# A change to a kernel

A Trainium2 kernel in raw Bass for eight cores. Each change is traced through the code before it is run; then its result is given, and at the end why.

## The inputs

From the reference program:

~~~python
D_MODEL = 1024
BATCH = 1
SEQ = 512
DEPTH = 2
CHUNK = 64
EPS = 1e-6
N_A_LAYERS = DEPTH // 2
N_B_LAYERS = DEPTH - N_A_LAYERS
SSM_EXPAND = 2
D_INNER = SSM_EXPAND * D_MODEL
SSM_HEAD_DIM = 64
N_SSM_HEADS = D_INNER // SSM_HEAD_DIM
N_SSM_GROUPS = 8
HEADS_PER_GROUP = N_SSM_HEADS // N_SSM_GROUPS
D_STATE = 128
SSM_CONV = 4
D_CONV_CH = D_INNER + 2 * N_SSM_GROUPS * D_STATE
D_IN_PROJ = D_INNER + D_CONV_CH + N_SSM_HEADS
ATT_HEAD_DIM = 64
N_Q_HEADS = D_MODEL // ATT_HEAD_DIM
N_KV_HEADS = 4
Q_PER_KV = N_Q_HEADS // N_KV_HEADS
Q_DIM = N_Q_HEADS * ATT_HEAD_DIM
KV_DIM = N_KV_HEADS * ATT_HEAD_DIM
WINDOW = 128
WINDOW_CHUNKS = WINDOW // CHUNK
D_FF = 2816
FFN_CONV = 3
kernel_name = "yoco_mamba2_swa_sink_convffn"
~~~

The reference program's inputs, by name, type and shape, before any split over the cores:

~~~text
x: float32 [1, 512, 1024]
a_norm_pre: float32 [1, 1024]
a_in_proj: float32 [1, 1024, 6176]
a_conv_w: float32 [1, 4, 4096]
a_conv_b: float32 [1, 4096]
a_dt_bias: float32 [1, 32]
a_a_log: float32 [1, 32]
a_d_skip: float32 [1, 32]
a_gate_norm: float32 [1, 2048]
a_out_proj: float32 [1, 2048, 1024]
a_norm_post: float32 [1, 1024]
kv_norm: float32 [1024]
w_kv: float32 [1024, 512]
b_kv: float32 [512]
b_norm_pre: float32 [1, 1024]
w_q: float32 [1, 1024, 1024]
b_q: float32 [1, 1024]
sinks: float32 [1, 16]
w_o: float32 [1, 1024, 1024]
b_o: float32 [1, 1024]
b_norm_post: float32 [1, 1024]
f_norm_pre: float32 [2, 1024]
f_up: float32 [2, 1024, 5632]
f_conv_w: float32 [2, 3, 5632]
f_conv_b: float32 [2, 5632]
f_down: float32 [2, 2816, 1024]
f_norm_post: float32 [2, 1024]
~~~

## The kernel

This version passes the check below. Parts that the changes do not touch are left out, as marked.

~~~python
from contextlib import ExitStack
import numpy as np
import concourse.bass as bass
from concourse import mybir
from concourse.alu_op_type import AluOpType as ALU
F32, F32R = mybir.dt.float32, mybir.dt.float32r
ACT = mybir.ActivationFunctionType
AX_X = mybir.AxisListType.X
EXP_SET = "natural_log_exp_and_others"
P = 128
CORES = 8
DM, SEQ, EPS = 1024, 512, 1e-6
KT = DM // P
DI, NG, NH = 2048, 8, 32
HG = NH // NG
SC = 128
DFF = 2816
# ... lines 18 to 25 stand in the diff
NU = NV + 2
HALO = 4
NC_ = NU + HALO
W0, WC0, V0, Q0T = SEQ - NU, SEQ - NC_, SEQ - NV, SEQ - NQ
L2 = 3 * SC - W0
CS0 = 2 * SC - 1
NCS, CW = SEQ - CS0, W0 - CS0
OUT_K = DI // P
GROUP_SLABS = 6
N_IN = NG * GROUP_SLABS
# ... lines 36 to 46 left out
FIRST_BANKS = (2, 0, 1, 7, 4, 5)
# ... lines 48 to 53 left out
PLACES, _order = [], list(range(RING))
for _n in range(N_SLABS):
# ... lines 56 to 59 left out
    PLACES.append((_place, _held[-1] if _held else None, len(_held) + 1))
    _order.append(_place)
_cols, _n = {}, 0
for _name, _count in (("a_pre", KT), ("a_conv", 4 * 32), ("a_convb", 32), ("a_gate", OUT_K), ("a_post", KT),
                      ("kvn", KT), ("b_kv", 4), ("b_pre", KT), ("b_q", KT), ("b_o", KT), ("b_post", KT),
                      ("f_pre", 2 * KT), ("f_conv", 2 * 3 * 2 * FT), ("f_convb", 2 * 2 * FT), ("f_post", 2 * KT)):
# ... lines 66 to 73 stand in the diff
    def done(self, ins):
        ins.then_inc(self.sem, 1)
        self.n += 1
    def wait(self):
        self.eng.wait_ge(self.sem, self.n)
    def link(self, ins):
        self.done(ins)
        self.wait()
def mid(ap, n):
    p, f = ap.shape
    return ap.rearrange("p (o f) -> p o f", o=1).to_broadcast([p, n, f])
def col(k, name, i):
    return k.par[:, COL[name] + i:COL[name] + i + 1]
# ... lines 87 to 94 stand in the diff
            sp.wait_ge(k.slab_used, N_IN)
        sp.dma_start(k.raw[place], k.d_slabs[n * P:(n + 1) * P, :]).then_inc(k.raw_loaded[place], 16)
    def x_tiles(*tiles):
        for c in tiles:
            sp.dma_start(k.h[:, c, :], k.d_x[:, c, :]).then_inc(k.x_loaded[c], 16)
    sp.dma_start(k.wdt[:, :], k.d_wdt).then_inc(k.wdt_loaded, 16)
    sp.dma_start(k.par[:, :], k.d_par).then_inc(k.par_loaded, 16)
# ... lines 102 to 107 left out
    sp.dma_start(k.hpar[:, :], k.d_hpar).then_inc(k.small_loaded, 16)
    sp.dma_start(k.dtmask[:, :], k.d_dtmask).then_inc(k.small_loaded, 16)
    for half in range(2):
        rows = slice(64 * half, 64 * half + 64)
        sp.dma_start(k.dskip[rows, :], k.d_dskip[half:half + 1, :].to_broadcast([64, 16])).then_inc(k.small_loaded, 16)
    for n in range(3, U0):
        slab(n)
    sp.dma_start(k.nsink[:, :], k.d_sinks.to_broadcast([NQ, 16])).then_inc(k.late_loaded, 16)
    sp.dma_start(k.amask[:, :], k.d_amask).then_inc(k.late_loaded, 16)
    sp.dma_start(k.colmask[:, :], k.d_colmask.to_broadcast([P, NQ])).then_inc(k.late_loaded, 16)
    sp.dma_start(k.rows[:, :], k.d_rows.to_broadcast([OUT, DM])).then_inc(k.late_loaded, 16)
    for n in range(U0, N_SLABS):
        slab(n)
    for half in range(2):
        sp.wait_ge(k.final_done, half + 1)
        t = slice(half * 512, (half + 1) * 512)
        sp.dma_start(k.d_out[:, t], k.down[:, half, :]).then_inc(k.stored, 16)
    sp.wait_ge(k.stored, 32)
def pool_program(k, pool):
    pool.memset(k.ones[:, :], 1.0).then_inc(k.ones_set, 1)
# ... lines 128 to 130 left out
    pool.affine_select(out=k.tri[:, :], in_=k.ones[:, :], compare_op=ALU.is_ge, fill=0.0,
                       base=0, pattern=[[1, P]], channel_multiplier=-1).then_inc(k.consts_ready, 1)
    def add_squares(t, width):
        for c in range(1, KT):
            pool.wait_ge(k.bsq_done, 16 * t + KT + c + 1)
            if c > 1:
# ... lines 137 to 167 stand in the diff
    def weights(n, c, w=P):
        return k.raw[PLACES[n][0]][:, c * w:(c + 1) * w]
    def slab(n, bank, block):
        slab_ready(n)
        for c in range(KT):
            last = block(n, c, bank)
        last.then_inc(k.slab_used, 1)
    def first_slabs(jobs, parts_done, base, also=None, skew=0):
        for step in range(KT + skew * (len(jobs) - 1)):
# ... lines 177 to 180 left out
            for j, (n, bank, block) in enumerate(jobs):
# ... lines 182 to 187 left out
                if c == KT - 1:
                    last.then_inc(k.slab_used, 1)
    pe.wait_ge(k.ones_set, 1)
    pe.wait_ge(k.consts_ready, 2)
    def keep_clock(n, bank=7, at=0):
        for _ in range(n):
            last = pe.matmul(ps[:, bank, at:at + P], k.ones[:, :], k.ones[:, :], start=True, stop=True)
        return last
    def ssd_1(g):
        p = g % 2
        pe.wait_ge(k.xbc_done, g * 4 + 2)
        if g == 0:
            pe.wait_ge(k.z_scaled, 2)
            pe.wait_ge(k.xbc_scaled, 4)
# ... lines 202 to 217 left out
        pe.matmul(ps[:, 3, L2:NU], k.bt[p][:, 3 * SC:], k.ct[p][:, L2:NU], start=True, stop=True).then_inc(k.cb_ready, 1)
    def ssd_2(g):
        pe.wait_ge(k.btok_done, g + 1)
        pe.wait_ge(k.xtok_done, g * 4 + 4)
        pe.wait_ge(k.cbm_done, g + 1)
        for c in range(3):
            out = ps[:, 4, c * 256:(c + 1) * 256] if c < 2 else ps[:, 3, 0:256]
# ... lines 225 to 231 stand in the diff
                last = pe.matmul(ps[r, 5 + j, t], k.xdt[:, c, hh * 64:hh * 64 + 64],
                                 k.csb[g % 2][:, hh, CW + t.start:CW + t.stop], start=True, stop=True)
        last.then_inc(k.ydiag_ready, 1)
    def ssd_4(g):
        pe.wait_ge(k.state_done, g + 1)
        for j, bank in enumerate((7, 4)):
            for c, t in enumerate((slice(0, L2), slice(L2, NU))):
                last = pe.matmul(ps[:, bank, t], k.hst[:, c, j * P:(j + 1) * P], k.ct[g % 2][:, t], start=True, stop=True)
        last.then_inc(k.yoff_ready, 1)
    def ssd_5(g):
        pe.wait_ge(k.gsq_added, g + 1)
        pe.matmul(ps[:, 3, 0:NU], k.ones[:, :], k.gsq[0][:, :], start=True, stop=True).then_inc(k.gate_sums_ready, 1)
    def token_columns():
        pe.wait_ge(k.dtw_done, 1)
        for c in range(4):
            for i, src in enumerate((k.dt_, k.ncs, k.dtw)):
                last = pe.transpose(ps[:, 4, c * 96 + i * NH:c * 96 + (i + 1) * NH], src[:, c * SC:(c + 1) * SC], k.ident[0:NH, 0:NH])
        last.then_inc(k.tok_ready, 1)
    def in_proj_group(G):
        g = G - 1
        for j in range(GROUP_SLABS if G < NG else 2):
            n = G * GROUP_SLABS - 2 + j
            if n < GROUP_SLABS:
                slab(n, FIRST_BANKS[n], window)
                continue
            if G == 1 and j < 5:
                pe.wait_ge(k.xbc_scaled, j - 1)
            elif j < 3:
                pe.wait_ge(k.xbc_scaled, G * 4 + j - 2)
            elif j < 5:
                pe.wait_ge(k.z_scaled, G * 2 + j - 4)
            else:
                pe.wait_ge(k.xbc_scaled, G * 4 + 1)
# ... lines 265 to 293 left out
    for G in range(1, NG + 1):
# ... lines 295 to 299 left out
    def slab_rows(n, src, width, start=False, order=range(KT), free={}):
# ... lines 301 to 466 left out
    for ct in range(CT1):
        if ct >= 3:
            pe.wait_ge(k.u1_done, ct - 2)
        for i in range(4):
# ... lines 471 to 476 left out
            last.then_inc(k.slab_used, 1)
            if n == U1 + 1:
                sum_squares(k.h1sq_done, 3)
    def down_pair(p, ct):
        for e in range(2):
            last = pe.matmul(ps[OUT * e:OUT * e + OUT, 4 + ct, :], k.f1[:, 2 * p + e, :], weights(D1 + 2 * p + e, ct, 512),
                             start=(p == 0), stop=(p == FT // 2 - 1))
            if ct:
                last.then_inc(k.slab_used, 1)
# ... lines 486 to 503 left out
        if ct == 0:
            last.then_inc(k.down_ready, 1)
# ... lines 506 to 520 stand in the diff
        return act.activation(out, out, ACT.Exp, scale=-0.5)
    act.preload_act_table_set(EXP_SET)
# ... lines 523 to 529 stand in the diff
        act.activation(k.hs[:, c, 0, :], k.h[:, c, :], ACT.Copy, scale=col(k, "a_pre", c)).then_inc(k.hi_part_done, 1)
        if c >= 2:
# ... lines 532 to 545 stand in the diff
        act.activation(k.dte[:, :], k.dta[:, :], ACT.Exp, scale=-1.0).then_inc(k.dt_exp, 1)
        act.activation(k.aneg[:, :], k.hpar[:, 1:2], ACT.Exp).then_inc(k.dt_exp, 1)
        tap0(0, 1)
        act.wait_ge(k.dt_u, 1)
        own.link(act.activation(k.dtl[:, :], k.dtu[:, :], ACT.Ln))
        act.activation(k.dtr[:, :], k.dtl[:, :], ACT.Exp, scale=-1.0).then_inc(k.dt_exp, 1)
    def decay_sums():
        act.wait_ge(k.cs_done, 1)
        act.dma_start(k.d_cs, k.cs[:, :]).then_inc(k.cs_stored, 16)
        for c in range(4):
            t = slice(c * SC, (c + 1) * SC)
            act.activation(k.dtw[:, t], k.cs[:, t], ACT.Exp, scale=-1.0, bias=k.cs[:, (c + 1) * SC - 1:(c + 1) * SC]).then_inc(k.dt_exp, 1)
    def load_cs(g):
        if g >= 2:
            act.wait_ge(k.ydiag_ready, g - 1)
        rows = k.d_cs[g * HG:(g + 1) * HG, CS0:SEQ].rearrange("(o h) t -> o h t", o=1)
        act.dma_start(k.csb[g % 2][:, :, :], rows.to_broadcast([P, HG, NCS])).then_inc(k.cs_loaded[g % 2], 16)
    def tap0(G, i):
        tile = (G * 2, G * 2 + 1, G + 16, G + 24)[i]
        if G or i >= 2:
            act.wait_ge(k.xbc_done, G * 4 + i - 1)
        act.wait_ge(k.xbc_scaled, G * 4 + i + 1)
        src, dst = (k.xbc[1][:, HALO:NC_], k.cacc[1][:, 0:NU]) if i == 3 else (k.xbc[i % 2][:, :], k.cacc[i % 2][:, :])
        act.activation(dst, src, ACT.Identity, bias=col(k, "a_convb", tile), scale=col(k, "a_conv", 3 * 32 + tile)).then_inc(k.tap0_done, 1)
    def conv_silu(G, i):
# ... lines 571 to 575 left out
        act.activation(dst, k.cacc[1][:, 0:NU] if i == 3 else k.cacc[i % 2][:, :], ACT.Silu).then_inc(k.xbc_done, 1)
    def exps(g):
        act.wait_ge(k.cs_loaded[g % 2], 16 * (g // 2 + 1))
        if g >= 2:
            act.wait_ge(k.y_done, g * 2 - 2)
        for half in range(2):
            r = slice(64 * half, 64 * half + 64)
            src = k.csb[g % 2][r, :, :].rearrange("p (j e) t -> p e j t", e=2)[:, half, :, CW:NCS]
# ... lines 584 to 592 stand in the diff
            act.wait_ge(k.state_ready, g)
        act.activation(k.btok[:, :, :], ps[:, 7, 0:3 * SC].rearrange("p (c n) -> p c n", c=3), ACT.Copy).then_inc(k.btok_done, 1)
    def gate_copy(g):
# ... lines 596 to 598 left out
        act.activation(k.grstd[:, :], ps[:, 3, 0:NU], ACT.Copy).then_inc(k.gate_copied, 1)
    def gate_rstd(g):
        act.wait_ge(k.gate_copied, g + 1)
        rsqrt(k.grstd[:, :], k.grstd[:, :], scale=1.0 / (DI // NG)).then_inc(k.gate_rstd_done, 1)
    def y_squares(g):
        for j in range(2):
            act.wait_ge(k.y_done, g * 2 + j + 1)
            if j == 0 and g:
# ... lines 607 to 619 stand in the diff
            act.wait_ge(k.z_scaled, g * 2 + j + 1)
            act.activation(k.sz[:, j, :], k.sz[:, j, :], ACT.Silu).then_inc(k.z_done, 1)
        act.preload_act_table_set(EXP_SET)
# ... lines 623 to 626 left out
        if G < NG:
            load_cs(g + 1)
        if g == 0:
            b_tokens(0)
            tap0(1, 0)
            exps(0)
# ... lines 633 to 664 stand in the diff
    gate_copy(NG - 1)
    gate_rstd(NG - 1)
    def mix_squares(t, end, width):
        for m in range(KT):
            if m < KT - 1:
                act.wait_ge(k.mix_ready, (KT - 1) * t + m + 1)
            else:
                act.wait_ge(k.slab_used, end)
            act.activation(k.sqs[:, m, 0:width], ps[:, m, 0:width], ACT.Square).then_inc(k.bsq_done, 1)
        act.wait_ge(k.sq_summed, 2 * t + 1)
        rsqrt(k.rpost[:, 0:width], ps[:, 0, 256:256 + width]).then_inc(k.rstd_done, 1)
    def next_parts(t, name, off, dst, h0, width):
        for c in range(KT):
            act.wait_ge(k.h_done, KT * t + c + 1)
            act.activation(dst[:, c, :], k.h[:, c, h0:SEQ], ACT.Copy, scale=col(k, name, off + c)).then_inc(k.part_done, 1)
            act.activation(k.sqs[:, c, 0:width], k.h[:, c, h0:SEQ], ACT.Square).then_inc(k.bsq_done, 1)
        act.wait_ge(k.sq_summed, 2 * t + 2)
        rsqrt(k.rpre[:, 0:width], ps[:, 7, 0:width]).then_inc(k.rstd_done, 1)
    mix_squares(0, U0, NU)
    next_parts(0, "f_pre", 0, k.hs0, W0, NU)
    for p in range(FT):
# ... lines 686 to 689 left out
        for v in range(2):
            tile = p + v * FT
            act.activation(k.cv[q][:, v, :], k.u[q][:, v, 2:NU], ACT.Identity, bias=col(k, "f_convb", tile),
                           scale=col(k, "f_conv", 2 * 2 * FT + tile)).then_inc(k.ftap0_done, 1)
# ... lines 694 to 707 left out
    def exp_scores(u):
        act.wait_ge(k.nmax_done, u + 1)
        for i in range(4):
            act.activation(k.probs[u][:, i, :], k.probs[u][:, i, :], ACT.Exp, bias=k.nmax[u][:, i:i + 1],
                           scale=CH ** -0.5, accum_out=k.psum_[u][:, i:i + 1])
# ... lines 713 to 743 left out
    for ct in range(CT1):
# ... lines 745 to 748 left out
        for i in range(4):
            tile = 2 * ct + i % 2 + (i // 2) * FT
            last = act.activation(k.cv1[q][:, i, :], k.u1[q][:, i, 2:NQ], ACT.Identity,
                                  bias=col(k, "f_convb", 2 * FT + tile), scale=col(k, "f_conv", (3 + 2) * 2 * FT + tile))
# ... lines 753 to 756 left out
    def low_half(half):
        if half == 0:
            act.wait_ge(k.down_ready, 1)
        else:
            act.wait_ge(k.slab_used, N_SLABS)
        act.activation(k.lowd[:, half, :], ps[OUT:2 * OUT, 4 + half, :], ACT.Copy).then_inc(k.lowd_done, 1)
# ... lines 763 to 771 left out
def dve_program(k, dve):
    ps = k.ps
    own = Steps(dve, k.dve_own)
    dve.memset(k.eps[:, :], EPS).then_inc(k.eps_set, 1)
    dve.wait_ge(k.wdt_hi_done, 1)
    dve.tensor_tensor(k.wdt_lo[:, :], k.wdt[:, :], k.wdt_hi[:, :], ALU.subtract).then_inc(k.wdt_lo_done, 1)
    dve.wait_ge(k.par_loaded, 16)
    for c in range(KT):
        dve.wait_ge(k.hi_part_done, c + 1)
        dve.scalar_tensor_tensor(out=k.hs[:, c, 1, :], in0=k.h[:, c, :], scalar=col(k, "a_pre", c), in1=k.hs[:, c, 0, :],
                                 op0=ALU.mult, op1=ALU.subtract).then_inc(k.lo_part_done, 1)
        dve.wait_ge(k.sq_done, c + 1)
        if c == 0:
            dve.tensor_copy(k.acc[:, :], k.sq[0][:, :]).then_inc(k.sq_added, 1)
        else:
            dve.wait_ge(k.sq_added, c)
            dve.tensor_tensor(k.acc[:, :], k.acc[:, :], k.sq[c % 2][:, :], ALU.add).then_inc(k.sq_added, 1)
    dve.wait_ge(k.rstd_done, 1)
    def scale_xbc(G, i):
        dve.wait_ge(k.slab_used, G * GROUP_SLABS + i + 1)
        if G or i >= 2:
            dve.wait_ge(k.conv_done, G * 4 + i - 1)
            dve.wait_ge(k.tap0_done, G * 4 + i - 1)
        bank = (2, 0, 1, 2)[i] if G else FIRST_BANKS[i]
# ... lines 796 to 804 stand in the diff
        tile = (G * 2, G * 2 + 1, G + 16, G + 24)[i]
        acc, u = k.cacc[i % 2], k.xbc[i % 2]
        dve.wait_ge(k.xbc_scaled, G * 4 + i + 1)
        dve.wait_ge(k.tap0_done, G * 4 + i + 1)
        for s in (1, 2, 3):
            src, dst = (u[:, HALO - s:NC_ - s], acc[:, 0:NU]) if i == 3 else (u[:, 0:SEQ - s], acc[:, s:SEQ])
            ins = dve.scalar_tensor_tensor(out=dst, in0=src, scalar=col(k, "a_conv", (3 - s) * 32 + tile), in1=dst,
                                           op0=ALU.mult, op1=ALU.add)
            if s < 3:
                own.link(ins)
            else:
                ins.then_inc(k.conv_done, 1)
    def scale_z(g, j):
# ... lines 818 to 828 stand in the diff
        conv(0, 0)
        scale_xbc(0, 1)
        dve.wait_ge(k.dt_exp, 1)
        dve.tensor_scalar(k.dtu[:, :], k.dte[:, :], 1.0, None, ALU.add).then_inc(k.dt_u, 1)
        dve.wait_ge(k.dt_u, 1)
        own.link(dve.tensor_scalar(k.dta[:, :], k.dtu[:, :], -1.0, None, ALU.add))
        own.link(dve.tensor_tensor(k.dte[:, :], k.dte[:, :], k.dta[:, :], ALU.subtract))
    def decay_steps():
        dve.wait_ge(k.dt_exp, 3)
        own.link(dve.tensor_tensor(k.dte[:, :], k.dte[:, :], k.dtr[:, :], ALU.mult))
        own.link(dve.tensor_tensor(k.dte[:, :], k.dte[:, :], k.dtl[:, :], ALU.add))
        own.link(dve.scalar_tensor_tensor(out=k.dt_[:, :], in0=k.dtx[:, :], scalar=0.0, in1=k.dte[:, :], op0=ALU.max, op1=ALU.add))
        own.link(dve.tensor_tensor(k.dt_[:, :], k.dt_[:, :], k.dtmask[:, :], ALU.mult))
        own.link(dve.tensor_scalar(k.dta[:, :], k.dt_[:, :], k.aneg[:, :], -1.0, ALU.mult, ALU.mult))
        for c in range(4):
            t = slice(c * SC, (c + 1) * SC)
            own.done(dve.tensor_tensor_scan(out=k.cs[:, t], data0=k.ones[0:NH, :], data1=k.dta[:, t], initial=0.0,
                                            op0=ALU.mult, op1=ALU.add))
        own.wait()
        dve.tensor_scalar(k.ncs[:, :], k.cs[:, :], -1.0, None, ALU.mult).then_inc(k.cs_done, 1)
    def dt_columns():
        dve.wait_ge(k.dt_exp, 7)
        dve.wait_ge(k.cs_done, 1)
        dve.tensor_tensor(k.dtw[:, :], k.dtw[:, :], k.dt_[:, :], ALU.mult).then_inc(k.dtw_done, 1)
    def token_columns():
        dve.wait_ge(k.tok_ready, 1)
# ... lines 855 to 872 stand in the diff
        if g:
            dve.wait_ge(k.ydiag_ready, g)
        for j in range(2):
            dve.wait_ge(k.xtok_ready, g * 2 + j + 1)
            for dst, i, c0, n in ((k.xdt, 0, 2, 2), (k.xdd, 2, 0, 3)):
                h0 = g * HG + 2 * j
                w = tokv[:, c0:c0 + n, i, h0:h0 + 2].rearrange("p c (h o) -> p c h o", o=1)
                dve.tensor_tensor(dst[:, :, j * P:(j + 1) * P].rearrange("p c (h d) -> p c h d", h=2),
                                  ps[:, 5 + j, c0 * SC:(c0 + n) * SC].rearrange("p (c h d) -> p c h d", c=n, h=2),
# ... lines 882 to 890 stand in the diff
        if g:
            dve.wait_ge(k.yoff_ready, g)
        for c in (1, 2):
            w = k.dec[g % 2][:, :, c - 1:c].to_broadcast([P, HG, 64])
            before = ps[:, 4, 0:256] if c == 1 else k.hst[:, 0, :]
            own.link(dve.tensor_tensor(k.htmp[:, :].rearrange("p (h d) -> p h d", h=HG),
                                       before.rearrange("p (h d) -> p h d", h=HG), w, ALU.mult))
            added = ps[:, 4, 256:512] if c == 1 else ps[:, 3, 0:256]
            ins = dve.tensor_tensor(k.hst[:, c - 1, :], k.htmp[:, :], added, ALU.add)
# ... lines 900 to 903 left out
    def ssd_4(g):
        dve.wait_ge(k.ydiag_ready, g + 1)
        for j in range(2):
# ... lines 907 to 915 left out
            dve.tensor_tensor(k.yg[:, tile % 4, :], k.yt[j][:, :], k.sz[:, j, :], ALU.mult).then_inc(k.y_done, 1)
    def add_gate_squares(g):
        dve.wait_ge(k.gsq_done, g * 2 + 2)
        dve.tensor_tensor(k.gsq[0][:, :], k.gsq[0][:, :], k.gsq[1][:, :], ALU.add).then_inc(k.gsq_added, 1)
    def norm_y(g):
        dve.wait_ge(k.gate_rstd_done, g + 1)
# ... lines 922 to 932 stand in the diff
            dt_columns()
            scale_xbc(1, 0)
            token_columns()
        x_tokens(g)
        ssd_1(g)
# ... lines 938 to 946 stand in the diff
                scale_xbc(G, 0)
                conv(G, 0)
        ssd_3(g)
# ... lines 950 to 955 stand in the diff
            conv(G, 1)
            scale_xbc(G, 2)
            if g:
                add_gate_squares(g)
# ... lines 960 to 965 stand in the diff
    conv(0, 1)
    scale_xbc(0, 2)
# ... lines 968 to 970 left out
    for G in range(1, NG + 1):
# ... lines 972 to 974 left out
    def boundary(t, w_post, off, h0, width):
# ... lines 976 to 982 left out
        for c in range(KT):
            own.wait()
            dve.tensor_tensor(k.h[:, c, h0:SEQ], k.h[:, c, h0:SEQ], k.mix[:, c, 0:width], ALU.add).then_inc(k.h_done, 1)
# ... lines 986 to 989 left out
    def f_product(p):
# ... lines 991 to 993 left out
        dve.tensor_tensor(k.f0[:, p, :], k.cv[q][:, 0, :], k.cv[q][:, 1, :], ALU.mult).then_inc(k.f_prod_done, 1)
    for p in range(FT):
        q, b = p % 2, 2 * (p % 3)
        dve.wait_ge(k.slab_used, U0 + 2 * p + 2)
        dve.tensor_tensor(k.u[q][:, :, :], ps[:, b:b + 2, 0:NU], mid(k.rpre[:, 0:NU], 2), ALU.mult).then_inc(k.u_done, 1)
# ... lines 999 to 1001 left out
        for s in (1, 2):
            for v in range(2):
# ... lines 1004 to 1008 left out
                ins = dve.scalar_tensor_tensor(out=k.cv[q][:, v, :], in0=k.u[q][:, v, 2 - s:NU - s], scalar=w, in1=k.cv[q][:, v, :],
# ... lines 1010 to 1038 left out
        for i, bank in enumerate(SCORE_BANKS[u]):
# ... lines 1040 to 1045 left out
        own.link(dve.scalar_tensor_tensor(out=k.nmax[u][:, :], in0=k.rmax[u][:, :], scalar=-(CH ** -0.5), in1=sink, op0=ALU.mult, op1=ALU.min))
# ... lines 1047 to 1106 left out
    for ct in range(CT1):
# ... lines 1108 to 1115 left out
        for s in (1, 2):
            if s == 2:
                own.wait()
            for i in range(4):
                tile = 2 * ct + i % 2 + (i // 2) * FT
                ins = dve.scalar_tensor_tensor(out=k.cv1[q][:, i, :], in0=k.u1[q][:, i, 2 - s:NQ - s],
# ... lines 1122 to 1127 left out
    for half in range(2):
        dve.wait_ge(k.lowd_done, half + 1)
        dve.tensor_tensor(k.down[:, half, :], ps[0:OUT, 4 + half, :], k.lowd[:, half, :], ALU.add).then_inc(k.down_done, 1)
# ... lines 1131 to 1133 left out
    dve.tensor_tensor(k.ss[:, 2:3], k.ss[:, 0:1], k.ss[:, 1:2], ALU.add).then_inc(k.ss_added, 1)
    dve.wait_ge(k.residual_ready, 1)
    dve.wait_ge(k.rcol_done, 3)
    own.wait()
    for half in range(2):
        dve.scalar_tensor_tensor(out=k.down[:, half, :], in0=k.outw[:, half, :], scalar=k.rcol[:, 0:1], in1=ps[0:OUT, 6 + half, :],
                                 op0=ALU.mult, op1=ALU.add).then_inc(k.final_done, 1)
def trunk(nc, d_x, d_slabs, d_wdt, d_par, d_hpar, d_dskip, d_sinks, d_rows, d_dtmask, d_amask, d_colmask, d_out):
# ... lines 1142 to 1146 left out
    with ExitStack() as ctx:
        def sb(stack, name, shape, dt=F32):
            return stack.enter_context(nc.sbuf_tensor(name, shape, dt))
        def two(stack, name, shape, dt=F32):
            return [sb(stack, f"{name}{i}", shape, dt) for i in range(2)]
        k.h = sb(ctx, "h", [P, KT, SEQ])
        k.raw = [sb(ctx, f"raw{s}", [P, DM])[:, :] for s in range(RING)]
        k.par = sb(ctx, "par", [P, N_COLS])
        k.ones, k.ident, k.tri = (sb(ctx, x, [P, P]) for x in ("ones", "ident", "tri"))
        k.eps = sb(ctx, "eps", [P, 1])
        k.rpre = sb(ctx, "rpre", [P, SEQ])
        k.sq = two(ctx, "sq", [P, SEQ])
# ... lines 1159 to 1170 stand in the diff
                k.xdt, k.xdd = sb(s2, "xdt", [P, 2, 256]), sb(s2, "xdd", [P, 3, 256])
                k.cbm = sb(s2, "cbm", [P, NU])
                k.hst, k.htmp = sb(s2, "hst", [P, 2, 256]), sb(s2, "htmp", [P, 256])
                k.dec = two(s2, "dec", [P, HG, 2])
                k.tok = sb(s2, "tok", [P, 4 * 96])
                k.yt, k.yo = two(s2, "yt", [P, NU]), k.htmp[:, 0:NU]
                k.yg, k.grstd = sb(s2, "yg", [P, 4, NU]), sb(s2, "grstd", [P, NU])
                k.gsq = [k.sq[j][:, 0:NU] for j in range(2)]
                k.hpar, k.aneg = sb(s2, "hpar", [NH, 2]), sb(s2, "aneg", [NH, 1])
                k.dskip = sb(s2, "dskip", [P, OUT_K])
                with ExitStack() as s3:
                    k.wdt = sb(s3, "wdt", [P, KT * NH])
                    k.wdt_hi, k.wdt_lo = (sb(s3, x, [P, KT * NH], F32R) for x in ("wdt_hi", "wdt_lo"))
                    k.acc = sb(s3, "acc", [P, SEQ])
                    k.dtx, k.dta, k.dte, k.dtu, k.dt_, k.ncs, k.cs, k.dtmask = (
                        sb(s3, x, [NH, SEQ]) for x in ("dtx", "dta", "dte", "dtu", "dt_", "ncs", "cs", "dtmask"))
                    k.dtr, k.dtl, k.dtw = k.ncs, k.acc[0:NH, :], k.dtu
                with ExitStack() as s3:
                    k.yn = sb(s3, "yn", [P, OUT_K, NU])
            k.rows = sb(st, "rows", [OUT, DM])
            k.nsink, k.amask, k.colmask = sb(st, "nsink", [NQ, 16]), sb(st, "amask", [NQ, NV]), sb(st, "colmask", [P, NQ])
            k.rpost = sb(st, "rpost", [P, NU])
            k.raw += [sb(st, f"more{i}", [P, DM])[:, :] for i in range(MORE)]
            k.sqs, k.mix = sb(st, "sqs", [P, KT, NU]), sb(st, "mix", [P, KT, NU])
# ... lines 1195 to 1219 left out
        k.ps = ctx.enter_context(nc.psum_tensor("ps", [P, 8, 512], F32))
        def sems(*names):
# ... lines 1222 to 1229 stand in the diff
            "wdt_hi_done", "wdt_lo_done", "dt_ready", "dt_scaled", "dt_exp", "dt_u", "cs_done")
        k.dtw_done, k.tok_ready, k.tok_done, k.cs_stored = sems(
# ... lines 1232 to 1239 stand in the diff
            "yoff_ready", "y_done")
        k.gsq_done, k.gsq_added, k.gate_copied, k.gate_sums_ready, k.gate_rstd_done, k.yn_done = sems(
            "gsq_done", "gsq_added", "gate_copied", "gate_sums_ready", "gate_rstd_done", "yn_done")
        k.mix_ready, k.bsq_done, k.bsq_added, k.sq_summed, k.h_done, k.part_done, k.warmed = sems(
            "mix_ready", "bsq_done", "bsq_added", "sq_summed", "h_done", "part_done", "warmed")
        k.u_done, k.ftap0_done, k.fconv_done, k.fsilu_done, k.f_prod_done = sems(
            "u_done", "ftap0_done", "fconv_done", "fsilu_done", "f_prod_done")
        k.hq_done, k.kv_scaled, k.kv_done, k.vtok_ready, k.vtok_done, k.qz_zeroed, k.qz_done = sems(
            "hq_done", "kv_scaled", "kv_done", "vtok_ready", "vtok_done", "qz_zeroed", "qz_done")
        k.scores_ready, k.masked, k.nmax_done, k.exp_done, k.probs_done, k.pt_ready, k.pta_done = sems(
            "scores_ready", "masked", "nmax_done", "exp_done", "probs_done", "pt_ready", "pta_done")
        k.o_ready, k.o_done, k.half_ready, k.mixt_done, k.osq_done, k.sq1_summed, k.rcol_done = sems(
            "o_ready", "o_done", "half_ready", "mixt_done", "osq_done", "sq1_summed", "rcol_done")
        k.h1_done, k.hs1_done, k.h1sq_done, k.u1_done, k.f1tap0_done, k.conv1_done, k.f1silu_done, k.f1_prod_done = sems(
            "h1_done", "hs1_done", "h1sq_done", "u1_done", "f1tap0_done", "conv1_done", "f1silu_done", "f1_prod_done")
        k.down_ready, k.lowd_done, k.down_done, k.residual_ready, k.ss_done, k.ss_added, k.final_done = sems(
            "down_ready", "lowd_done", "down_done", "residual_ready", "ss_done", "ss_added", "final_done")
        k.raw_loaded = [ctx.enter_context(nc.semaphore(f"raw_loaded{s}")) for s in range(RING + MORE)]
        k.ptb_done = [ctx.enter_context(nc.semaphore(f"ptb_done{i}")) for i in range(2)]
        k.cs_loaded = [ctx.enter_context(nc.semaphore(f"cs_loaded{i}")) for i in range(2)]
        k.x_loaded = [ctx.enter_context(nc.semaphore(f"x_loaded{c}")) for c in range(KT)]
        block = ctx.enter_context(nc.Block())
        @block.sync
        def _(sp):
            sp_program(k, sp)
        @block.gpsimd
        def _(pool):
            pool_program(k, pool)
        @block.tensor
        def _(pe):
            pe_program(k, pe)
        @block.scalar
        def _(act):
            act_program(k, act)
        @block.vector
        def _(dve):
            dve_program(k, dve)
def kernel(**inputs):
# ... lines 1278 to 1286 left out
    xbc = DI // P
# ... lines 1288 to 1317 left out
    for core in range(CORES):
        first = (core + 1) * OUT - SEQ
# ... lines 1320 to 1323 left out
        own = {
            "x": padded[core * OUT:core * OUT + SEQ].T.reshape(KT, P, SEQ).transpose(1, 0, 2),
            "dtmask": np.broadcast_to(within.astype(np.float32), (NH, SEQ)),
            "amask": np.where(seen, np.float32(0), np.float32(-1e30)),
            "colmask": within[Q0T:].astype(np.float32)[None],
        }
        own = {n: np.ascontiguousarray(v) for n, v in own.items()} | arrays
# ... lines 1331 to 1338 left out
~~~

## The check

Each version is built for the chip and then run in the instruction-level simulator with its race detector on. The run must end, and the outputs must be finite and agree with the reference within bounds. A version can fail by a data race, a semaphore race, a deadlock, NaN or inf, wrong values, a read of memory that it has not written, or a refusal by the build. The simulator fills memory that was never written with NaN and refuses most reads of bytes that still belong to an earlier tile.

## Change 1, to the kernel above

~~~diff
--- before.py
+++ after.py
@@ -18,8 +18,10 @@
 FT = DFF // P
 CH = 64
 RING = 6
-MORE = 18
+MORE = 16
+HALVES = 5
 EARLY = 4
+POOL_LOWS = 6
 OUT = CH
 NQ = OUT + 2
 NV = 3 * CH
@@ -66,8 +68,12 @@
     _cols[_name] = _n
     _n += _count
 COL, N_COLS = _cols, _n
+def split_order(n):
+    return n // GROUP_SLABS * 3 + n % GROUP_SLABS if n < N_IN and n % GROUP_SLABS < 3 else None
 class Core:
-    pass
+    def lo_ready(self, n):
+        i = split_order(n)
+        return (self.lo_pool, i + 1) if i < POOL_LOWS else (self.lo_dve, i - POOL_LOWS + 1)
 class Steps:
     def __init__(self, eng, sem):
         self.eng, self.sem, self.n = eng, sem, 0
@@ -87,8 +93,8 @@
 def sp_program(k, sp):
     def slab(n):
         place, before, _ = PLACES[n]
-        if before is not None and before < N_IN:
-            sp.wait_ge(k.lo_pool, before + 1)
+        if before is not None and split_order(before) is not None:
+            sp.wait_ge(*k.lo_ready(before))
         elif before is not None:
             sp.wait_ge(k.slab_used, before + 1)
         elif n == MORE0:
@@ -137,31 +143,41 @@
                 pool.wait_ge(k.bsq_added, t * (KT - 1) + c - 1)
             before = k.stream_sums[:, 0:width] if c > 1 else k.sqs[:, 0, 0:width]
             pool.tensor_tensor(k.stream_sums[:, 0:width], before, k.sqs[:, c, 0:width], ALU.add).then_inc(k.bsq_added, 1)
-    for n in range(N_IN):
-        s = n % RING
-        pool.wait_ge(k.hi_act, n + 1)
-        pool.tensor_tensor(k.wlo[s][:, :], k.raw[PLACES[n][0]], k.whi[s][:, :], ALU.subtract).then_inc(k.lo_pool, 1)
+    def window_part(c):
+        pool.wait_ge(k.x_loaded[c], 16)
+        pool.tensor_scalar(k.hw[:, c, :], k.h[:, c, WC0:SEQ], col(k, "a_pre", c), None, ALU.mult).then_inc(k.window_done, 1)
+    splits = [n for n in range(N_IN) if split_order(n) is not None]
+    for n in splits[:3]:
+        low_slab(k, pool, n)
+    pool.wait_ge(k.par_loaded, 16)
+    for c in range(KT):
+        window_part(c)
+    for n in splits[3:POOL_LOWS]:
+        low_slab(k, pool, n)
     add_squares(0, NU)
     add_squares(1, NV)
+def low_slab(k, eng, n):
+    i = split_order(n)
+    eng.wait_ge(k.hi_act, i + 1)
+    eng.tensor_tensor(k.wlo[i % HALVES][:, :], k.raw[PLACES[n][0]], k.whi[i % HALVES][:, :], ALU.subtract).then_inc(k.lo_ready(n)[0], 1)
 def pe_program(k, pe):
     ps = k.ps
     def parts(n, c, w=P):
-        s = n % RING
+        s = split_order(n) % HALVES
         return k.whi[s][:, c * w:(c + 1) * w], k.wlo[s][:, c * w:(c + 1) * w]
     def full(n, c, bank):
         wh, wl = parts(n, c)
         pe.matmul(ps[:, bank, :], wh, k.hs[:, c, 0, :], start=(c == 0), stop=False)
         pe.matmul(ps[:, bank, :], wh, k.hs[:, c, 1, :], start=False, stop=False)
         return pe.matmul(ps[:, bank, :], wl, k.hs[:, c, 0, :], start=False, stop=(c == KT - 1))
-    def split(n, c, bank, src, width, start, stop):
-        wh, wl = parts(n, c)
-        pe.matmul(ps[:, bank, 0:2 * width], wh, src, start=start, stop=False)
-        return pe.matmul(ps[:, bank, 0:width], wl, src[:, 0, :], start=False, stop=stop)
     def window(n, c, bank):
-        return split(n, c, bank, k.hs[:, c, :, WC0:SEQ], NC_, c == 0, c == KT - 1)
+        if n < GROUP_SLABS and n % GROUP_SLABS == 3:
+            pe.wait_ge(k.window_done, c + 1)
+        src = k.hw[:, c, :] if n % GROUP_SLABS == 3 else k.hw[:, c, HALO:]
+        return pe.matmul(ps[:, bank, 0:src.shape[1]], weights(n, c), src, start=(c == 0), stop=(c == KT - 1))
     def slab_ready(n):
-        if n < N_IN:
-            pe.wait_ge(k.lo_pool, n + 1)
+        if split_order(n) is not None:
+            pe.wait_ge(*k.lo_ready(n))
         else:
             place, _, held = PLACES[n]
             pe.wait_ge(k.raw_loaded[place], 16 * held)
@@ -225,7 +241,7 @@
             last = pe.matmul(out, k.btok[:, c, :], k.xdd[:, c, :], start=True, stop=True)
         last.then_inc(k.state_ready, 1)
     def ssd_3(g):
-        pe.wait_ge(k.m_done, g * 4 + 4)
+        pe.wait_ge(k.m_done, g * 2 + 2)
         for hh in range(HG):
             j, r = hh // 2, slice(64 * (hh % 2), 64 * (hh % 2) + 64)
             for c, t in enumerate((slice(0, L2), slice(L2, NU))):
@@ -506,15 +522,13 @@
 def act_program(k, act):
     ps = k.ps
     own = Steps(act, k.act_own)
-    made = [0]
-    def his(end):
-        for n in range(made[0], min(end, N_IN)):
-            if n >= RING:
-                act.wait_ge(k.slab_used, n - RING + 1)
-            place, _, held = PLACES[n]
-            act.wait_ge(k.raw_loaded[place], 16 * held)
-            act.activation(k.whi[n % RING][:, :], k.raw[place], ACT.Copy).then_inc(k.hi_act, 1)
-        made[0] = max(made[0], end)
+    def high(G, j):
+        n, i = G * GROUP_SLABS + j, 3 * G + j
+        if i >= HALVES:
+            act.wait_ge(k.slab_used, (i - HALVES) // 3 * GROUP_SLABS + (i - HALVES) % 3 + 1)
+        place, _, held = PLACES[n]
+        act.wait_ge(k.raw_loaded[place], 16 * held)
+        act.activation(k.whi[i % HALVES][:, :], k.raw[place], ACT.Copy).then_inc(k.hi_act, 1)
     def rsqrt(out, src, scale=1.0 / DM):
         n = src.shape[0]
         own.link(act.activation(out, src, ACT.Ln, bias=k.eps[0:n, :], scale=scale))
@@ -523,7 +537,7 @@
     act.wait_ge(k.eps_set, 1)
     act.wait_ge(k.wdt_loaded, 16)
     act.activation(k.wdt_hi[:, :], k.wdt[:, :], ACT.Copy).then_inc(k.wdt_hi_done, 1)
-    his(1)
+    high(0, 0)
     act.wait_ge(k.par_loaded, 16)
     for c in range(KT):
         act.wait_ge(k.x_loaded[c], 16)
@@ -532,14 +546,13 @@
             act.wait_ge(k.sq_added, c - 1)
         act.activation(k.sq[c % 2][:, :], k.h[:, c, :], ACT.Square).then_inc(k.sq_done, 1)
         if c in (1, 3):
-            his((c + 1) // 2 + 1)
-    his(RING)
+            high(0, (c + 1) // 2)
     act.wait_ge(k.small_loaded, 16 * 4)
     act.wait_ge(k.sums_ready, 1)
     rsqrt(k.rpre[:, :], ps[:, 6, :]).then_inc(k.rstd_done, 1)
     def softplus_steps():
         tap0(0, 0)
-        his(RING + 1)
+        high(1, 0)
         act.wait_ge(k.dt_scaled, 1)
         own.link(act.activation(k.dtx[:, :], k.dta[:, :], ACT.Identity, bias=k.hpar[:, 0:1]))
         own.link(act.activation(k.dta[:, :], k.dtx[:, :], ACT.Abs))
@@ -584,9 +597,13 @@
             act.activation(k.e2[g % 2][r, :, :], src, ACT.Exp).then_inc(k.e_done, 1)
         act.activation(k.dec[g % 2][:, :, :], k.csb[g % 2][:, :, 0:SC + 1:SC], ACT.Exp).then_inc(k.e_done, 1)
     def decays(g):
+        if g == 0:
+            act.wait_ge(k.tok_done, 1)
         for hh in range(HG):
-            act.wait_ge(k.seg_done, g * HG + hh + 1)
-            act.activation(k.csb[g % 2][:, hh, CW:NCS], k.csb[g % 2][:, hh, CW:NCS], ACT.Exp).then_inc(k.l_done, 1)
+            h = g * HG + hh
+            for c, t in ((2, slice(CW, CW + L2)), (3, slice(CW + L2, NCS))):
+                last = act.activation(k.csb[g % 2][:, hh, t], k.csb[g % 2][:, hh, t], ACT.Exp, bias=k.tok[:, c * 96 + NH + h:c * 96 + NH + h + 1])
+            last.then_inc(k.l_done, 1)
     def b_tokens(g):
         act.wait_ge(k.btok_ready, g + 1)
         if g:
@@ -607,13 +624,13 @@
                 act.wait_ge(k.gate_sums_ready, g)
             act.activation(k.gsq[j][:, :], k.yg[:, (g * 2 + j) % 4, :], ACT.Square).then_inc(k.gsq_done, 1)
     def in_group(G):
-        g, first = G - 1, G * GROUP_SLABS - 2 + RING
-        his(first + 1)
+        g = G - 1
+        if G + 1 < NG:
+            high(G + 1, 0)
         if g:
             gate_copy(g - 1)
         conv_silu(g, 2)
         conv_silu(g, 3)
-        his(first + 2)
         if g:
             b_tokens(g)
         for j in range(2):
@@ -633,32 +650,31 @@
         else:
             gate_rstd(g - 1)
         decays(g)
-        if G < NG:
-            if g == 0:
-                tap0(1, 1)
-            his(first + 3)
-            exps(g + 1)
-            if g:
-                tap0(G, 0)
         if G == NG:
             return
+        if g == 0:
+            tap0(1, 1)
+        exps(g + 1)
+        if g:
+            tap0(G, 0)
+        if G + 1 < NG:
+            high(G + 1, 1)
         conv_silu(G, 0)
-        his(first + 4)
         if g:
             tap0(G, 1)
         y_squares(g)
         conv_silu(G, 1)
         tap0(G, 2)
-        his(first + 5)
-        his(first + 6)
+        if G + 1 < NG:
+            high(G + 1, 2)
         tap0(G, 3)
     softplus_steps()
     conv_silu(0, 0)
     tap0(0, 2)
     conv_silu(0, 1)
-    his(RING + 2)
+    high(1, 1)
     tap0(0, 3)
-    his(RING + 4)
+    high(1, 2)
     for G in range(1, NG + 1):
         in_group(G)
     y_squares(NG - 1)
@@ -796,9 +812,7 @@
         if i == 3:
             if G:
                 dve.wait_ge(k.z_scaled, G * 2)
-            own.link(dve.tensor_tensor(k.wtmp[:, :, :], ps[:, bank, 0:2 * NC_].rearrange("p (a t) -> p a t", a=2),
-                                       mid(k.rpre[:, WC0:SEQ], 2), ALU.mult))
-            dve.tensor_tensor(k.xbc[1][:, 0:NC_], k.wtmp[:, 0, :], k.wtmp[:, 1, :], ALU.add).then_inc(k.xbc_scaled, 1)
+            dve.tensor_tensor(k.xbc[1][:, 0:NC_], ps[:, bank, 0:NC_], k.rpre[:, WC0:SEQ], ALU.mult).then_inc(k.xbc_scaled, 1)
         else:
             dve.tensor_tensor(k.xbc[i % 2][:, :], ps[:, bank, :], k.rpre[:, :], ALU.mult).then_inc(k.xbc_scaled, 1)
     def conv(G, i):
@@ -818,11 +832,8 @@
         dve.wait_ge(k.slab_used, g * GROUP_SLABS + GROUP_SLABS - 1 + j)
         if g:
             dve.wait_ge(k.y_done, g * 2)
-        dve.wait_ge(*((k.z_scaled, g * 2 + 1) if j else (k.xbc_scaled, g * 4 + 4)))
         bank = j if g else FIRST_BANKS[4 + j]
-        own.link(dve.tensor_tensor(k.wtmp[:, :, :], ps[:, bank, 0:2 * NC_].rearrange("p (a t) -> p a t", a=2),
-                                   mid(k.rpre[:, WC0:SEQ], 2), ALU.mult))
-        dve.tensor_tensor(k.sz[:, j, :], k.wtmp[:, 0, HALO:], k.wtmp[:, 1, HALO:], ALU.add).then_inc(k.z_scaled, 1)
+        dve.tensor_tensor(k.sz[:, j, :], ps[:, bank, 0:NU], k.rpre[:, W0:SEQ], ALU.mult).then_inc(k.z_scaled, 1)
     def dt_steps():
         dve.wait_ge(k.dt_ready, 1)
         dve.tensor_tensor(k.dta[:, :], ps[0:NH, 3, :], k.rpre[0:NH, :], ALU.mult).then_inc(k.dt_scaled, 1)
@@ -855,18 +866,10 @@
         dve.tensor_copy(k.tok[:, :], ps[:, 4, 0:4 * 96]).then_inc(k.tok_done, 1)
         dve.wait_ge(k.tok_done, 1)
     tokv = k.tok[:, :].rearrange("p (c i h) -> p c i h", c=4, i=3)
-    def segments(g):
-        dve.wait_ge(k.cs_loaded[g % 2], 16 * (g // 2 + 1))
-        dve.wait_ge(k.e_done, g * 3 + 3)
-        for hh in range(HG):
-            for c, t in ((2, slice(CW, CW + L2)), (3, slice(CW + L2, NCS))):
-                h = g * HG + hh
-                last = dve.tensor_scalar(k.csb[g % 2][:, hh, t], k.csb[g % 2][:, hh, t], tokv[:, c, 1, h:h + 1], 0.0, ALU.add, ALU.min)
-            last.then_inc(k.seg_done, 1)
     def ssd_1(g):
         dve.wait_ge(k.cb_ready, g + 1)
         if g:
-            dve.wait_ge(k.m_done, g * 4)
+            dve.wait_ge(k.m_done, g * 2)
         dve.tensor_tensor(k.cbm[:, 0:L2], ps[:, 3, 0:L2], k.tri[:, SC - L2:SC], ALU.mult)
         dve.tensor_tensor(k.cbm[:, L2:NU], ps[:, 3, L2:NU], k.tri[:, :], ALU.mult).then_inc(k.cbm_done, 1)
     def x_tokens(g):
@@ -882,9 +885,10 @@
                                   w.to_broadcast([P, n, 2, 64]), ALU.mult).then_inc(k.xtok_done, 1)
     def ssd_2(g):
         dve.wait_ge(k.cbm_done, g + 1)
-        for hh in range(HG):
-            dve.wait_ge(k.l_done, g * 4 + hh + 1)
-            dve.tensor_tensor(k.csb[g % 2][:, hh, CW:NCS], k.csb[g % 2][:, hh, CW:NCS], k.cbm[:, :], ALU.mult).then_inc(k.m_done, 1)
+        for j in range(2):
+            dve.wait_ge(k.l_done, g * HG + 2 * j + 2)
+            m = k.csb[g % 2][:, 2 * j:2 * j + 2, CW:NCS]
+            dve.scalar_tensor_tensor(out=m, in0=m, scalar=1.0, in1=mid(k.cbm[:, :], 2), op0=ALU.min, op1=ALU.mult).then_inc(k.m_done, 1)
     def ssd_3(g):
         dve.wait_ge(k.state_ready, g + 1)
         dve.wait_ge(k.e_done, g * 3 + 3)
@@ -922,11 +926,12 @@
         for tile in (2 * g, 2 * g + 1):
             dve.scalar_tensor_tensor(out=k.yn[:, tile, :], in0=k.yg[:, tile % 4, :], scalar=col(k, "a_gate", tile),
                                      in1=k.grstd[:, :], op0=ALU.mult, op1=ALU.mult).then_inc(k.yn_done, 1)
+    def low(G, j):
+        if G < NG:
+            low_slab(k, dve, G * GROUP_SLABS + j)
     def in_group(G):
         g = G - 1
         scale_z(g, 0)
-        if g:
-            segments(g)
         scale_z(g, 1)
         if g == 0:
             decay_steps()
@@ -938,9 +943,9 @@
         if g == 0:
             scale_xbc(1, 1)
             conv(1, 0)
-            segments(g)
         else:
             norm_y(g - 1)
+        low(G + 1, 0)
         ssd_2(g)
         if G < NG:
             if g:
@@ -950,6 +955,7 @@
         if g and G < NG:
             scale_xbc(G, 1)
         ssd_4(g)
+        low(G + 1, 1)
         if G < NG:
             if g == 0:
                 add_gate_squares(0)
@@ -960,6 +966,7 @@
             conv(G, 2)
             scale_xbc(G, 3)
             conv(G, 3)
+            low(G + 1, 2)
     dve.wait_ge(k.small_loaded, 16 * 4)
     scale_xbc(0, 0)
     dt_steps()
@@ -1159,12 +1166,12 @@
         k.stream_sums = k.sq[0]
         with ExitStack() as st:
             with ExitStack() as s2:
-                k.whi = [sb(s2, f"whi{s}", [P, DM], F32R) for s in range(RING)]
-                k.wlo = [sb(s2, f"wlo{s}", [P, DM], F32R) for s in range(RING)]
+                k.whi = [sb(s2, f"whi{s}", [P, DM], F32R) for s in range(HALVES)]
+                k.wlo = [sb(s2, f"wlo{s}", [P, DM], F32R) for s in range(HALVES)]
                 k.hs = sb(s2, "hs", [P, KT, 2, SEQ], F32R)
                 k.xt, k.bt, k.ct = two(s2, "xt", [P, 2, SEQ]), two(s2, "bt", [P, SEQ]), two(s2, "ct", [P, NU])
                 k.cacc, k.xbc = two(s2, "cacc", [P, SEQ]), two(s2, "xbc", [P, SEQ])
-                k.wtmp = sb(s2, "wtmp", [P, 2, NC_])
+                k.hw = sb(s2, "hw", [P, KT, NC_])
                 k.sz, k.e2 = sb(s2, "sz", [P, 2, NU]), two(s2, "e2", [P, 2, NU])
                 k.csb = two(s2, "csb", [P, HG, NCS])
                 k.btok = sb(s2, "btok", [P, 3, P])
@@ -1222,8 +1229,8 @@
             return [ctx.enter_context(nc.semaphore(name)) for name in names]
         k.wdt_loaded, k.par_loaded, k.small_loaded, k.late_loaded, k.stored, k.ones_set, k.consts_ready, k.eps_set = sems(
             "wdt_loaded", "par_loaded", "small_loaded", "late_loaded", "stored", "ones_set", "consts_ready", "eps_set")
-        k.hi_act, k.lo_pool, k.slab_used, k.act_own, k.dve_own = sems(
-            "hi_act", "lo_pool", "slab_used", "act_own", "dve_own")
+        k.hi_act, k.lo_pool, k.lo_dve, k.window_done, k.slab_used, k.act_own, k.dve_own = sems(
+            "hi_act", "lo_pool", "lo_dve", "window_done", "slab_used", "act_own", "dve_own")
         k.hi_part_done, k.lo_part_done, k.sq_done, k.sq_added, k.sums_ready, k.rstd_done = sems(
             "hi_part_done", "lo_part_done", "sq_done", "sq_added", "sums_ready", "rstd_done")
         k.wdt_hi_done, k.wdt_lo_done, k.dt_ready, k.dt_scaled, k.dt_exp, k.dt_u, k.cs_done = sems(
@@ -1232,8 +1239,8 @@
             "dtw_done", "tok_ready", "tok_done", "cs_stored")
         k.xbc_scaled, k.tap0_done, k.conv_done, k.xbc_done, k.z_scaled, k.z_done, k.e_done = sems(
             "xbc_scaled", "tap0_done", "conv_done", "xbc_done", "z_scaled", "z_done", "e_done")
-        k.seg_done, k.l_done, k.cb_ready, k.cbm_done, k.m_done = sems(
-            "seg_done", "l_done", "cb_ready", "cbm_done", "m_done")
+        k.l_done, k.cb_ready, k.cbm_done, k.m_done = sems(
+            "l_done", "cb_ready", "cbm_done", "m_done")
         k.btok_ready, k.btok_done, k.xtok_ready, k.xtok_done, k.state_ready, k.state_done, k.ydiag_ready = sems(
             "btok_ready", "btok_done", "xtok_ready", "xtok_done", "state_ready", "state_done", "ydiag_ready")
         k.yoff_ready, k.y_done = sems(
~~~

### Trace

1. Hunks in order.
- Constants: MORE 18→16, HALVES=5, POOL_LOWS=6.
- `split_order`, `lo_ready`: order of the split slabs, and the semaphore that announces each low half.
- SP `slab`: waits `lo_ready(before)` or `slab_used`.
- Pool: `window_part` writes `hw`; six lows; `low_slab` is shared with DVE.
- PE: `parts` modulo 5; `window` is one fp32 matmul; `slab_ready`; `m_done` counts 2 per group.
- ACT: `high` replaces `his`; `decays` takes a `tok` bias and writes `csb`.
- DVE: `wtmp` and `segments` go; `ssd_2` becomes two fused ops; `low` is added.
- SBUF: whi and wlo 5 each, `hw` for `wtmp`. Semaphores: `lo_dve` and `window_done` in, `seg_done` out.

2. Split numbering. n=0,1,2→i=0,1,2; n=6,7,8→3,4,5; n=12→6; n=44→23. Pool handles i<6 with `lo_pool` i+1, and its list is `splits[:3]`, then `splits[3:6]`. DVE calls `low(G+1, j)` for groups 2 to 7, so i=6 gives `lo_dve` 1 and i=23 gives 18. ACT calls (0,0),(0,1),(0,2),(1,0),(1,1),(1,2),(2,0),… up to (7,2) through `if G + 1 < NG`. `hi_act` i+1 therefore names the right slab.

3. Is a half overwritten while PE reads it? `high` with i=5 waits `slab_used` 1 (slab 0). With i=6 it waits 2, and with i=23 it has order 18, slab 36, value 37. The low of the same i waits `hi_act` i+1, so it inherits that wait. Both are ordered.

4. Raw ring. A split slab's raw bytes are read by `high` and then `low_slab`; SP waits for the low. An unsplit slab's are read by PE, and SP waits `slab_used` before+1. PE waits `raw_loaded[place]` for the unsplit ones. The middle of PLACES is left out; a plain ring of six is assumed for the counts below.

5. `hw`. Pool waits `x_loaded[c]` and `par_loaded`, then writes all 198 columns (NU=194, NC_=198). PE waits `window_done` c+1 in slab 3. Slabs 4 and 5 come later on PE (n=4,5 at G=1), so nothing reads it early. Both operands are fp32 SBUF tiles and the output is 198 or 194 columns of one bank. GpSimd touches only SBUF. `scale_xbc` i=3 reads 0:198, and `scale_z` reads 0:194 with `rpre[W0:SEQ]`, also 194.

6. Deadlock? At G=1 ACT opens with `high(2,0)`, needing raw slab 12. SP first passes slab 11, which needs `slab_used` 6. PE issues slabs 4 and 5 back to back, because `continue` skips the waits, so that can be met. At G=4, `high(5,0)` needs slab 30 loaded, hence slab 23 used. PE's j=1 waits `xbc_scaled` 15, which DVE gave in the preceding group. `low(5,1)` follows `ssd_4(3)`; ACT reaches `high(5,1)` after `exps(4)` and `tap0(4,0)`, whose inputs DVE has already made. `low(5,2)` follows `scale_xbc(4,3)`, and ACT needs only `xbc_scaled` 19 from `tap0(4,2)` before `high(5,2)`. At G=7 and 8 `low` and `high` both fall away. No cycle appears in the printed lines.

7. Space and overlay. whi+wlo+hs take 40960+32768=73728 bytes. The late small tiles take 4096+64+768+264+776=5968, and 16 raw tiles end at 71504 before padding. The extra raw tiles stay inside memory released by `slab_used` N_IN. The s2 sum falls by 8192+1584 and rises by 6336. Tiles on lines 1195 to 1219 are unseen.

8. Removed waits in `scale_z` and `scale_xbc` protected only `wtmp`, which is gone. `sz` keeps `y_done` g*2, and `xbc[1]` keeps `conv_done` and `tap0_done`.

9. `ssd_2`: j=0 waits `l_done` 4g+2, j=1 waits 4g+4. Two increments a group match PE's `g * 2 + 2` and the `cbm` wait `g * 2`. Shapes are [P,2,194] against `mid(cbm,2)`. There is one non-tensor scalar and the start partitions are equal.

10. Decay values. The column `c*96+NH+h` equals `tokv[:, c, 1, h]`. `Exp(cs_t - cs_s)` is now taken before the clamp, so future sources s>t give a positive argument over up to 127 tokens and could overflow to inf. `min` with 1.0 turns that into 1 and the `tri` mask into 0, so the product stays finite. Whether such an inf occurs depends on unseen inputs.

11. Ordering around `decays`. The deleted `segments` held `dve.wait_ge(k.e_done, g * 3 + 3)` before the first overwrite of `csb`. The first overwrite is now ACT's. For g=0 the ACT order is `b_tokens(0)`, `tap0(1, 0)`, `exps(0)`, `decays(0)`. The last op of `exps(0)` reads `csb[0][:, :, 0:SC + 1:SC]`, columns 0 and 128. CW=318-255=63 and L2=66, so `decays(0)` hh=0 first writes columns 63 to 128. Column 128 is shared, and the e2 exps also read from column 63 on.

12. Does a wait stand between? The only one is `act.wait_ge(k.tok_done, 1)`. `tok_done` follows from `dtw_done` and `dt_exp` 7, which ACT raised before `exps(0)`, and from `scale_xbc(1,0)`. None of these follows `e_done`. For g≥1, `tap0(G,0)` after `exps`, then DVE's `conv_done`, then `conv_silu(G,0)` orders the pair. Only g=0 is bare.

13. Is FIFO enough? The Trainium skill's PSUM page says the ScalarE queue is strict FIFO, but the ScalarE page says consecutive ACTIVATEs overlap by about 93 ns, and no page promises that a read is complete before the next instruction's write. This kernel elsewhere orders the same kind of pair by semaphore: `tap0` waits ACT's own `xbc_done` before reusing `cacc`, DVE waits its own `m_done` before rewriting `cbm`, and the removed `wtmp` waits were DVE's own. Here that order is missing.

14. `tok` is read by ACT after `tok_done`, and no later writer is printed. `load_cs(g)` keeps `ydiag_ready` g-1, which follows the last read of `csb`.

15. Weighing. Ring, counts, shapes and space hold in the printed lines. The leading suspicion is the unordered read of `csb[0]` column 128 against its overwrite by `decays(0)`, present on every schedule if same-engine overwrites are judged. An inf before the clamp ranks second. On silicon the values would probably be right. The forecast leans to a data race, with real doubt. Should it pass, the riskiest access is that in-place Exp, ordered only by ACT's queue.

Verdict before the run: it fails with a data race (chance of passing: 50 in 100).

### Result

The version failed with a data race.

~~~text
RaceCondition: Single-core race (core 0)
WRITE(csb0) without proper synchronization with prior op READ(csb0) which is Activation instruction #52, but this WRITE is only synchronized with Activation instructions through #47.
Prior Instruction I-3626 : ACT Activation wait:S[cs_loaded0]>=16 out=[dt.float32@e20_set:[[388, 64], [1, 388]]] in=[dt.float32@csb0_set+63:[[1028, 64], [514, 2], [1, 194]], 0, 1, 0] func=ActivationFunctionType.Exp  update:S[e_done]++1
Current Instruction I-3630 : ACT Activation wait:S[tok_done]>=1 out=[dt.float32@csb0_set+63:[[1028, 128], [1, 66]]] in=[dt.float32@csb0_set+63:[[1028, 128], [1, 66]], dt.float32@tok_set+224:[[384, 128], [1, 1]], 1, 0] func=ActivationFunctionType.Exp 
~~~

## Trying a fix

Steps 11 and 12 found this. I-3626 is the first e2 Exp of `exps(0)`, reading `csb0` from column 63; I-3630 is the first Exp of `decays(0)`, waiting only `tok_done`. The repair restores the `e_done` wait dropped with `segments`, now on ACT, before the overwrite, for every group.

~~~diff
--- before.py
+++ after.py
@@ -598,4 +598,5 @@
         act.activation(k.dec[g % 2][:, :, :], k.csb[g % 2][:, :, 0:SC + 1:SC], ACT.Exp).then_inc(k.e_done, 1)
     def decays(g):
+        act.wait_ge(k.e_done, g * 3 + 3)
         if g == 0:
             act.wait_ge(k.tok_done, 1)
~~~

`exps(g)` raises `e_done` three times, to 3g+3, and always stands before `decays(g)` in ACT's order, while `exps(g + 1)` comes after it. The wait is therefore met by issued work and covers all three readers of `csb`, so it adds no deadlock. What remains is a second fault hidden by the first: an overflow before `min`, or another race in the left-out lines. Neither shows in the printed code. Chance of passing: 86 in 100.

The patched version produced NaN or inf.

~~~text
NonfiniteError: dt.float32@csb0_set+643:[[1028, 128], [1, 128]]_acted has 1264 nonfinite elements, 7.71484375%
~~~

### A second try, on top of the first

The run shows the first fault gone and a hidden one, ranked second in step 15. Offset 643 is 2·257 + 129, and 129 is CW + L2. So this is head slot 2, chunk 3, 128 columns, in `decays`; 1264 of 16384 elements are 7.71484375%. There `Exp` takes cs_t - cs_s before any clamp. For sources later than the target the argument is positive and overflows; the check refuses the activation's own output, so the later `min` with 1.0 cannot help. The change dropped the `min` at 0 together with `segments`. The argument must be clamped before `Exp`. Relu(cs_s - cs_t), then Exp at scale -1, does so on ACT without bringing back the DVE pass. It needs +cs as the bias column, hence `k.cs` in the transposes; `segments` was the only other printed user of that column.

~~~diff
--- before.py
+++ after.py
@@ -261,5 +261,5 @@
         pe.wait_ge(k.dtw_done, 1)
         for c in range(4):
-            for i, src in enumerate((k.dt_, k.ncs, k.dtw)):
+            for i, src in enumerate((k.dt_, k.cs, k.dtw)):
                 last = pe.transpose(ps[:, 4, c * 96 + i * NH:c * 96 + (i + 1) * NH], src[:, c * SC:(c + 1) * SC], k.ident[0:NH, 0:NH])
         last.then_inc(k.tok_ready, 1)
@@ -604,6 +604,9 @@
             h = g * HG + hh
             for c, t in ((2, slice(CW, CW + L2)), (3, slice(CW + L2, NCS))):
-                last = act.activation(k.csb[g % 2][:, hh, t], k.csb[g % 2][:, hh, t], ACT.Exp, bias=k.tok[:, c * 96 + NH + h:c * 96 + NH + h + 1])
-            last.then_inc(k.l_done, 1)
+                own.done(act.activation(k.csb[g % 2][:, hh, t], k.csb[g % 2][:, hh, t], ACT.Relu, scale=-1.0,
+                                        bias=k.tok[:, c * 96 + NH + h:c * 96 + NH + h + 1]))
+        own.wait()
+        for hh in range(HG):
+            act.activation(k.csb[g % 2][:, hh, CW:NCS], k.csb[g % 2][:, hh, CW:NCS], ACT.Exp, scale=-1.0).then_inc(k.l_done, 1)
     def b_tokens(g):
         act.wait_ge(k.btok_ready, g + 1)
~~~

Every `Exp` argument in `decays` is now at most 0, so no result exceeds 1; targets at or after their source keep their value up to rounding, and the rest meet the zero of `tri`. Eight `act_own` counts precede each wait, and `l_done` still gains four a group. `k.cs` is complete before `dtw_done`. The risks are a left-out reader of the sign-changed column and a further hidden fault in the left-out lines. Chance of passing: 85 in 100.

The patched version passed the check.

The run confirms both repairs together: the `e_done` wait orders the overwrite, and the clamp keeps each `decays` result finite. It was not run on a chip. The first try's "Neither shows in the printed code" is false: step 10 had named the unclamped `Exp`. The patch adds a `Relu` pass on ACT and none on DVE. The `min` with 1.0 and, in the printed lines, the `ncs` values now serve nothing.

## Why change 1 failed

The check wants an ACT read and a later ACT write of the same bytes ordered by a semaphore wait, directly or through a chain, or by an explicit drain; queue order does not count. Before the change DVE's `segments` waited `e_done`, and ACT's `decays` waited `seg_done`.

The second rule is that each activation's own output must be finite, so a later `min` or mask comes too late. `segments` had clamped the argument at 0 before `Exp`.

Chip harm from the race is unclear: the PSUM page calls the ScalarE queue strict FIFO and the ScalarE page says back-to-back ACTIVATEs overlap by about 93 ns, while the measured stale cases are reads after writes.

The trace in hindsight. Steps 11 to 13 decided the race, with the right missing wait.

Step 15, "unordered read of `csb[0]` column 128": that read is unordered too, but the reported one is the half 0 `e2` exponent, columns 63 to 256, which step 11 mentions in passing.

Step 10 foresaw the overflow, but "so the product stays finite" does not save the version: the `Exp` output itself is refused. Step 15 ranked it second; both faults were present.

Step 12, "For g≥1, `tap0(G,0)` after `exps`": `exps(1)` runs at g=0, where `if g` skips that call and `tap0(1, 0)` came earlier. `tap0(1, 2)` follows it and likely gives the order through left-out waits of `conv_silu`. The patched version waits `e_done` in each group.

Step 6, "ACT needs only `xbc_scaled` 19": `high(5, 2)` also waits `slab_used` 25 and its raw slab.

Steps 4, 6 and 7 lean on left-out lines, as does step 12's placement of `decay_sums`.

To carry over. When a write moves to another engine, even to the one that issued the earlier reads of its bytes, check that the deleted block's wait on those reads is carried over, or that a remaining wait proves the reads complete. Check too that a clamp still stands before the function that can overflow, not after it.
